# A change to a kernel

A Trainium2 kernel in Tile. Each change is traced through the code before it is run; then its result is given, and at the end why.

## The inputs

From the reference program:

~~~python
D_MODEL = 1024
BATCH = 1
SEQ = 512
DEPTH = 2
N_META = 16
D_ATTN = 512
D_REC = 512
D_MIX = D_ATTN + D_REC
ATTN_HEADS = 4
ATTN_HEAD_DIM = 64
V_HEAD_DIM = 2 * ATTN_HEAD_DIM
ROPE_DIM = ATTN_HEAD_DIM // 4
ROPE_THETA = 500000.0
REC_BLOCKS = 8
REC_BLOCK_DIM = D_REC // REC_BLOCKS
CONV_WIDTH = 4
LRU_C = 8.0
D_FF = -(-8 * D_MODEL // (3 * 256)) * 256
Q_BLOCK = 128
EPS = 1e-6
N_IN = 3 * D_ATTN + 2 * D_REC
CHUNK = 64
QBLOCK = 128
MIX_WIDTH = D_MODEL
HEAD_DIM = 64
CONV_WIDTH_2 = MIX_WIDTH // 4
CONV_K = 3
ATT_WIDTH = (MIX_WIDTH - CONV_WIDTH_2) // 2
DSA_HEADS = ATT_WIDTH // HEAD_DIM
CHK_HEADS = ATT_WIDTH // HEAD_DIM
ROPE_DIM_2 = HEAD_DIM // 4
IDX_HEADS = 8
IDX_DIM = 32
IDX_ROPE_DIM = IDX_DIM // 4
TOPK_MAX = 256
BAND_CHUNKS = 8
REL_CLIP = 128
REL_SIZE = (CHUNK - 1) + REL_CLIP + 1
MEM_LEN = 256
MEM_HEADS = 4
MEM_HEAD_DIM = D_MODEL // MEM_HEADS
D_FF_2 = 4 * D_MODEL
LN_EPS = 1e-5
ALPHA = (2.0 * DEPTH) ** 0.25
BETA = (8.0 * DEPTH) ** -0.25
def setup_inputs(seed=0):
    out = dict(first_inputs(seed))
    for name, value in second_inputs(seed + 1).items():
        if name != "x":
            out[name + "_2"] = value
    return out
def setup_inputs(seed=0):
    import zlib
    import numpy as np
    out = dict(_drawn_inputs(seed))
    spreads = {}
    factors = {'q_norm_g': 3.429, 'k_norm_g': 3.094, 'lambda_q2': 2.729, 'b_rg': 8.0, 'b_ig': 8.0}
    for name, (base, spread) in spreads.items():
        noise = np.random.default_rng([zlib.crc32(name.encode()), seed]).standard_normal(out[name].shape)
        drawn = base * np.exp(spread * noise) if base else spread * noise
        out[name] = __import__('jax').numpy.asarray(drawn.astype(out[name].dtype))
    for name, factor in factors.items():
        out[name] = (out[name] * factor).astype(out[name].dtype)
    return out
~~~

## The kernel

This version passes the check below. Parts that the changes do not touch are left out, as marked.

~~~python
import itertools
import math
from contextlib import ExitStack
import concourse.bass as bass
import concourse.tile as tile
from concourse import mybir
from concourse._compat import with_exitstack
F32 = mybir.dt.float32
F32R = mybir.dt.float32r
BF = mybir.dt.bfloat16
I32 = mybir.dt.int32
AF = mybir.ActivationFunctionType
OP = mybir.AluOpType
AX = mybir.AxisListType
D = 1024
S = 512
NM = 16
T = S + NM
FF1 = 2816
FF2 = 4096
SWAP = [i + 8 if i < 8 else i - 8 if i < 16 else i for i in range(32)]
G_MIX, G_FFN, QG, KG, SUB, CW, CB, BRG, BIG, LRU, RECG, LAM = 0, 8, 16, 17, 18, 19, 35, 39, 43, 47, 51, 55
N_PAR1 = 59
C_ID, C_BLK, C_MASK = 0, 128, 130
C_COS = C_MASK + 240
C_SIN = C_COS + T
C_INV = C_SIN + T
N_CST = C_INV + 4
LN_G, LN_B, CW2 = 0, 24, 48
N_PAR2 = 54
ALPHA = 4.0 ** 0.25
TWO_PI = (6.28125, float.fromhex("0x1.fb4p-10"), 2 * math.pi - 6.28125 - float.fromhex("0x1.fb4p-10"))
SWAP4 = [i + 4 if i < 4 else i - 4 if i < 8 else i for i in range(32)]
RSQRT = (0.7235756368277992, -0.8286977591370136, 0.7162484347877347, -0.6910104446405826)
LOW = -1e30
TAKEN = -3e38
@with_exitstack
def both_blocks(ctx: ExitStack, tc: tile.TileContext, xT, cst, par1, w1in, w1out, w1gu, w1dn, wgate,
                memT, pos, par2, rel, w2in, w2mix, w2mq, w2mkv, w2mo, w2f1, w2f2, out):
    nc = tc.nc
    consts = ctx.enter_context(tc.tile_pool(name="consts", bufs=1))
    wpool = ctx.enter_context(tc.tile_pool(name="w", bufs=1))
    res = ctx.enter_context(tc.tile_pool(name="res", bufs=1))
    psum = ctx.enter_context(tc.tile_pool(name="psum", bufs=1, space=bass.MemoryType.PSUM))
    BANKS = {"mm": 3, "sc": 2, "tr": 1, "av": 1, "bc": 1}
    EXTRA = {"mix1": None, "ff1": None, "mix2": "tr", "cross": "tr", "ff2": None}
    extra, turns = None, {}
    ALL = [(0, 264), (264, 528)]
    REAL = [(16, 528)]
    h = []
    for k in range(8):
        h.append(res.tile([128, T], F32, name=f"h{k}"))
    cs = consts.tile([128, C_COS], F32)
    ct = consts.tile([128, N_CST - C_COS], F32)
    xa = [(res.tile([128, T], F32R, name=f"xh{k}"), res.tile([128, T], F32R, name=f"xl{k}")) for k in range(8)]
    ident = cs[:, C_ID:C_ID + 128]
    blk = cs[:, C_BLK:C_BLK + 2]
    ones = consts.tile([128, 128], F32)
    nc.vector.memset(ones, 1.0 / D)
    one2 = consts.tile([128, 2], F32)
    nc.vector.memset(one2, 1.0)
    ident_b = consts.tile([128, 128], BF)
    mask_b = consts.tile([128, 240], BF)
    cos1, sin1 = ct[:, :T], ct[:, T:2 * T]
    inv = ct[:, 2 * T:]
    def f(ap):
        return ap.bitcast(F32)
    def weight(src, kt=8):
        raw = wpool.tile([128, 8, 128], F32, name="wraw", bufs=3)
        nc.sync.dma_start(raw[:, :kt], src)
        hi = wpool.tile([128, 8, 128], F32R, name="whi", bufs=3)
        nc.scalar.copy(hi[:, :kt], raw[:, :kt])
        lo = wpool.tile([128, 8, 128], F32R, name="wlo", bufs=3)
        nc.vector.tensor_sub(lo[:, :kt], raw[:, :kt], f(hi[:, :kt]))
        return hi, lo
    def mm3(ps, wh, wl, xh, xl, first, last):
        nc.tensor.matmul(ps, wh, xh, start=first, stop=False)
        nc.tensor.matmul(ps, wh, xl, start=False, stop=False)
        nc.tensor.matmul(ps, wl, xh, start=False, stop=last)
    def bank(name):
        n = turns[name] = turns.get(name, 0) + 1
        if name == extra and n % (BANKS[name] + 1) == 0:
            name = "bc"
        return psum.tile([128, 512], F32, name=name, bufs=BANKS[name])
    def share(part):
        nonlocal extra
        extra = EXTRA[part]
    def proj(w, xs, spans):
        got = []
        for a, b in spans:
            ps = bank("mm")
            for k, (xh, xl) in enumerate(xs):
                mm3(ps[:, :b - a], w[0][:, k], w[1][:, k], xh[:, a:b], xl[:, a:b], k == 0, k == len(xs) - 1)
            got.append((ps[:, :b - a], a, b))
        return got
    def split(hi, lo, x):
        nc.scalar.copy(hi, x)
        nc.vector.tensor_sub(lo, x, f(hi))
    def pieces(p, hi, lo, scale):
        nc.scalar.activation(hi, p, AF.Copy, scale=scale)
        nc.vector.scalar_tensor_tensor(lo, p, scale, f(hi), op0=OP.mult, op1=OP.subtract)
    def rsqrt(pool, v, rows, n):
        y = pool.tile([128, 16], F32, name="nwy", bufs=3)
        t = pool.tile([128, 16], F32, name="nwt", bufs=3)
        v, y, t = v[:rows, :n], y[:rows, :n], t[:rows, :n]
        nc.vector.tensor_scalar(y.bitcast(I32), v.bitcast(I32), -0.5, 1597463007.0, op0=OP.mult, op1=OP.add)
        u = pool.tile([128, 16], F32, name="nwu", bufs=3)[:rows, :n]
# ... lines 108 to 115 left out
    def rnorm(pool, xs, a, b, rhs, n, eps):
        c = rhs.shape[1]
        ch = 88 if (b - a) % 88 == 0 else 128
        J = (b - a) // ch
        ps = bank("av")
        for j in range(J):
            for e, x in enumerate(xs):
                nc.tensor.matmul(ps[:ch, 2 * j:2 * j + 2], x[:, a + ch * j:a + ch * j + ch], rhs[:, :2], start=e == 0,
                                 stop=e == len(xs) - 1)
        v = pool.tile([128, 16], F32, name="nwv", bufs=3)
        nc.vector.tensor_scalar(v[:ch, :2 * J], ps[:ch, :2 * J], 1.0 / n, eps, op0=OP.mult, op1=OP.add)
        y = rsqrt(pool, v, ch, 2 * J)
        got = []
        per = J if J * ch <= 512 else J // 2
        if rhs is blk:
            rep = pool.tile([128, 12, 64], F32, name="nrep", bufs=1)
            nc.scalar.copy(rep[:ch, :2 * J], y[:, :, None].to_broadcast([ch, 2 * J, 64]))
        for j0 in range(0, J, per):
            ps = bank("bc")
            for j in range(j0, j0 + per):
                src = rep[:ch, 2 * j:2 * j + 2].rearrange("p a b -> p (a b)") if rhs is blk else \
                    y[:, 2 * j:2 * j + 1].to_broadcast([ch, 128])
                nc.tensor.transpose(ps[:, ch * (j - j0):ch * (j - j0 + 1)], src, ident[:ch, :ch])
            got.append((ps[:, :ch * per], a + ch * j0, a + ch * (j0 + per)))
        return got
    def sumsq(pool, tiles, a, b):
        acc = pool.tile([128, T], F32, name="ss_acc", bufs=1)
        sq = pool.tile([128, T], F32, name="ss_sq", bufs=1)
        for i, t in enumerate(tiles):
            o = sq if i else acc
            nc.gpsimd.tensor_mul(o[:, a:b], t[:, a:b], t[:, a:b])
            if i:
                nc.gpsimd.tensor_add(acc[:, a:b], acc[:, a:b], sq[:, a:b])
        return [acc]
    WOUT = ((0, 1, 2, 3, 4, 5, 6, 7),)
    PAIRS = 3
    TOPK = (1, 2, 3)
    STEPS2 = ('I', 'V', 'i1', 'i2', 'i3', 'Q1', 'Q0', 'K', 'Q2', 'C0', 'd0', 'A00', 'C1', 'A01', 'p', 'A10', 'A11', 'C2', 'v0', 'd2', 'v1', 'p', 'p', 'd3', 'A20', 'd1', 'A21')
    STEPS1 = ("q01", "a0", "q2", "a1", "g01", "q3", "a2", "g2", "a3", "g3")
    QROWS = [(0, 16)] + [(16 + 128 * i, 144 + 128 * i) for i in range(4)]
    KEYS = [128, 256, 384, 512, 528]
    for l in range(2):
        share("mix1")
        lam_init = 0.8 - 0.6 * math.exp(-0.3 * l)
        late = REAL if l == 1 else ALL
        l0 = late[0][0]
        with ExitStack() as lay:
            small = lay.enter_context(tc.tile_pool(name="small", bufs=1))
            par = small.tile([128, N_PAR1], F32)
            nc.sync.dma_start(par, par1[l])
            def col(c):
                return par[:, c:c + 1]
            def prep(gain, a, b):
                for k in range(8):
                    hi, lo = xa[k]
                    nc.scalar.activation(hi[:, a:b], h[k][:, a:b], AF.Copy, scale=col(gain + k))
                    nc.vector.scalar_tensor_tensor(lo[:, a:b], h[k][:, a:b], col(gain + k), f(hi[:, a:b]),
                                                   op0=OP.mult, op1=OP.subtract)
            w0 = None
            if l == 0:
                w0 = weight(w1in[l, 12])
                for k in range(8):
                    nc.sync.dma_start(h[k], xT[k])
                nc.sync.dma_start(cs, cst[:, :C_COS])
                nc.vector.tensor_copy(ident_b, ident)
                nc.vector.tensor_copy(mask_b, cs[:, C_MASK:])
            prep(G_MIX, 0, T)
            if l == 0:
                with tc.tile_pool(name="first", bufs=1) as fp:
                    acc = fp.tile([128, T], F32)
                    for k in range(8):
                        sq = fp.tile([128, T], F32, name="sq", bufs=3)
                        nc.scalar.activation(sq if k else acc, h[k], AF.Square)
                        if k:
                            nc.vector.tensor_add(acc, acc, sq)
                    rows = rnorm(small, [acc], 0, T, one2, D, 1e-6)
            else:
                rows = rnorm(small, sumsq(small, h, 0, T), 0, T, one2, D, 1e-6)
            rbc = small.tile([128, T], F32, name="rbc", bufs=1)
            for p, a, b in rows:
                nc.scalar.copy(rbc[:, a:b], p)
            lt = small.tile([128, 8], F32)
            nc.vector.tensor_mul(lt[:, 0:1], col(LAM), col(LAM + 1))
# ... lines 199 to 205 left out
            gs = small.tile([128, 10], F32)
# ... lines 207 to 209 left out
            lc = small.tile([128, 9, 4], F32)
            L = par[:, LRU:LRU + 4]
# ... lines 212 to 226 left out
            with ExitStack() as mixer:
                actb = mixer.enter_context(tc.tile_pool(name="actb", bufs=1))
                at = mixer.enter_context(tc.tile_pool(name="at", bufs=1))
                with ExitStack() as recs:
                    rec = recs.enter_context(tc.tile_pool(name="rec", bufs=1, side="right"))
                    wg = wpool.tile([128, 8, 128], F32, name="wraw", bufs=3)
                    nc.sync.dma_start(wg, wgate[l])
                    wgh = rec.tile([128, 8, 128], F32R)
                    wgl = rec.tile([128, 8, 128], F32R)
# ... lines 236 to 239 left out
                    for i in range(4):
                        w = weight(w1in[l, 12 + i]) if i or w0 is None else w0
                        xr = rec.tile([128, T + 3], F32, name="xr", bufs=1)
# ... lines 243 to 245 left out
                        xc = rec.tile([128, T], F32, name="xc", bufs=1)
# ... lines 247 to 250 left out
                        xch = rec.tile([128, T], F32R, name="xch", bufs=1)
                        xcl = rec.tile([128, T], F32R, name="xcl", bufs=1)
                        split(xch, xcl, xc)
                        rg = rec.tile([128, T], F32, name="rg", bufs=1)
                        ig = rec.tile([128, T], F32, name="ig", bufs=1)
# ... lines 256 to 263 left out
                        d = rec.tile([128, T], F32, name="d", bufs=1)
# ... lines 265 to 273 left out
                        hh = at.tile([128, T], F32, name=f"hh{i}", bufs=1)
# ... lines 275 to 277 left out
                odd = odds.enter_context(tc.tile_pool(name="odd", bufs=1, side="right"))
                heads, mix = {}, [None] * 8
                def qkv(hd):
                    pool = at if hd % 2 == 0 else odd
                    qs = pool.tile([128, 2, T], F32R, name="qs", bufs=1)
                    k1 = pool.tile([128, 2, T], F32R, name="k1", bufs=1)
                    k2 = pool.tile([128, 2, T], F32R, name="k2", bufs=1)
                    for m, gain, spans in ((4 + hd, col(KG), ALL), (hd, gs[:, 0:1], late)):
                        w = weight(w1in[l, m])
                        raw = at.tile([128, T], F32, name="raw", bufs=3)
                        sq = at.tile([128, T], F32, name="sq", bufs=1)
# ... lines 289 to 298 left out
                        hi = at.tile([128, T], F32R, name="nh", bufs=1)
                        lo = at.tile([128, T], F32R, name="nl", bufs=1)
# ... lines 301 to 310 left out
                    raw = at.tile([128, T], F32, name="raw", bufs=3)
                    for p, a, b in proj(w, xa, ALL):
                        nc.vector.tensor_mul(raw[:, a:b], p, rbc[:, a:b])
                    vh = pool.tile([128, 5, 128], F32R, name="vh", bufs=1)
                    vl = pool.tile([128, 5, 128], F32R, name="vl", bufs=1)
# ... lines 316 to 326 left out
                def attend1(hd):
                    qs, k1, k2, vh, vl = heads[hd]
                    oT = at.tile([128, T], F32, name="oT", bufs=1)
                    sq = at.tile([128, T], F32, name="osq", bufs=1)
                    for grp in range(2):
# ... lines 332 to 334 left out
                        ath = at.tile([128, 5, 272], F32R, name="ath", bufs=1)
                        atl = at.tile([128, 5, 272], F32R, name="atl", bufs=1)
# ... lines 337 to 339 left out
                        for i in tiles:
# ... lines 341 to 345 left out
                            st = at.tile([128, 12], F32, name="st", bufs=3)
                            for c in range(2):
                                p = at.tile([128, T], F32, name="p", bufs=3)
# ... lines 349 to 396 left out
                    hi = actb.tile([128, T], F32R, name=f"bh{hd}")
                    lo = actb.tile([128, T], F32R, name=f"bl{hd}")
                    split(hi[:, l0:], lo[:, l0:], oT[:, l0:])
                    mix[hd] = hi, lo
                def gate(hd):
                    w = weight(w1in[l, 16 + hd])
                    gt = at.tile([128, T], F32, name="raw", bufs=3)
                    for p, a, b in proj(w, xa, late):
                        nc.vector.tensor_mul(gt[:, a:b], p, rbc[:, a:b])
                    nc.scalar.activation(gt[:, l0:], gt[:, l0:], AF.Gelu_apprx_tanh)
                    nc.vector.tensor_mul(hs[hd][:, l0:], hs[hd][:, l0:], gt[:, l0:])
                def recout():
                    rows = rnorm(small, sumsq(small, hs, l0, T), l0, T, one2, 512, 1e-6)
                    t2 = [at.tile([128, 2, T], F32R, name=n, bufs=1) for n in ("qs", "k1", "k2")]
                    t1 = [at.tile([128, 5, 128], F32R, name=n, bufs=1).rearrange("p a b -> p (a b)") for n in ("vh", "vl")]
                    spare = [t[:, e] for t in t2 for e in range(2)] + t1
                    for i in range(4):
                        for p, a, b in rows:
                            nc.vector.scalar_tensor_tensor(hs[i][:, a:b], hs[i][:, a:b], col(RECG + i), p, op0=OP.mult, op1=OP.mult)
                        hi, lo = spare[2 * i], spare[2 * i + 1]
                        split(hi[:, l0:T], lo[:, l0:T], hs[i][:, l0:])
                        mix[4 + i] = hi, lo
                def w_out(ks):
                    for m in range(8):
                        w = weight(w1out[l, m])
                        for a, b in late:
                            ps = bank("mm")
                            for k in ks:
                                mm3(ps[:, :b - a], w[0][:, k], w[1][:, k], mix[k][0][:, a:b], mix[k][1][:, a:b], k == ks[0],
                                    k == ks[-1])
                            nc.vector.tensor_add(h[m][:, a:b], h[m][:, a:b], ps[:, :b - a])
# ... lines 428 to 434 left out
            with ExitStack() as ffn:
                share("ff1")
                ff = ffn.enter_context(tc.tile_pool(name="ff", bufs=1))
                prep(G_FFN, l0, T)
                r2 = small.tile([128, T], F32, name="rbc", bufs=1)
                for p, a, b in rnorm(small, sumsq(small, h, l0, T), l0, T, one2, D, 1e-6):
                    nc.scalar.copy(r2[:, a:b], p)
                f0 = 0
                for nf in (8, 7, 7):
                    ys = []
                    for i in range(nf):
                        wg_ = weight(w1gu[l, 2 * (f0 + i)])
                        sg = ff.tile([128, T], F32, name="sg", bufs=3)
                        for p, a, b in proj(wg_, xa, late):
                            nc.vector.tensor_mul(sg[:, a:b], p, r2[:, a:b])
                        nc.scalar.activation(sg[:, l0:], sg[:, l0:], AF.Silu)
                        wu_ = weight(w1gu[l, 2 * (f0 + i) + 1])
                        su = ff.tile([128, T], F32, name="su", bufs=3)
                        for p, a, b in proj(wu_, xa, late):
                            nc.vector.tensor_mul(su[:, a:b], p, r2[:, a:b])
                        nc.vector.tensor_mul(su[:, l0:], su[:, l0:], sg[:, l0:])
                        hi = ff.tile([128, T], F32R, name=f"yh{i}")
                        lo = ff.tile([128, T], F32R, name=f"yl{i}")
                        split(hi[:, l0:], lo[:, l0:], su[:, l0:])
                        ys.append((hi, lo))
                    for m in range(8):
                        w = weight(w1dn[l, m, :, f0:f0 + nf], nf)
                        for p, a, b in proj(w, ys, late):
                            nc.vector.tensor_add(h[m][:, a:b], h[m][:, a:b], p)
                    f0 += nf
    FULL = [(0, S)]
    HALF = [(0, 256), (256, 512)]
    QT = [(128 * i, 128 * i + 128) for i in range(4)]
    x2 = [(hi[:, :S], lo[:, :S]) for hi, lo in xa]
    def X(k, a, b):
        return h[k][:, NM + a:NM + b]
    def phase(nm, w, xs, evac, head=0, tail=0, after=None):
        def one(ms, spans):
            ws = {}
            for sp in spans:
                for m in ms:
                    if m not in ws:
                        ws[m] = weight(w(m))
                    for p, a, b in proj(ws[m], xs, [sp]):
                        evac(m, p, a, b)
                if after and ms and ms[-1] == nm - 1:
                    after(*sp)
        one(list(range(head)), HALF)
        for m in range(head, nm - tail):
            one([m], FULL)
        one(list(range(nm - tail, nm)), HALF)
    with ExitStack() as blk2:
        sm = blk2.enter_context(tc.tile_pool(name="sm", bufs=1))
        tabs = []
        with tc.tile_pool(name="tab", bufs=1) as tb:
            halfpi = tb.tile([128, 1], F32)
            nc.vector.memset(halfpi, math.pi / 2)
            pi = tb.tile([128, S], I32)
            nc.sync.dma_start(pi, bass.AP(tensor=pos.tensor, offset=pos.offset, ap=[[0, 128], [1, S]]))
            pf = tb.tile([128, S], F32)
            nc.vector.tensor_copy(pf, pi)
            for n in range(2):
                ang = tb.tile([128, S], F32, name="ang")
                tn = tb.tile([128, S], F32, name="tn")
                if n:
                    co = sm.tile([128, S], F32, name="co")
                    si = sm.tile([128, S], F32, name="si")
                else:
                    co, si = cos1[:, :S], sin1[:, :S]
                nc.vector.tensor_scalar(ang, pf, inv[:, 2 * n:2 * n + 1], None, op0=OP.mult)
# ... lines 505 to 512 left out
                nc.scalar.activation(co, ang, AF.Sin, bias=halfpi, scale=-1.0)
                tabs.append((co, si))
        def parts(pool, name, shape=None, **kw):
            return (pool.tile(shape or [128, S], F32R, name=name + "h", **kw),
                    pool.tile(shape or [128, S], F32R, name=name + "l", **kw))
        def rope(p, a, b, tab, swap):
            co, si = tab
            t = sm.tile([128, S], F32, name="rt", bufs=1)
            u = sm.tile([128, S], F32, name="ru", bufs=1)
            nc.vector.stream_shuffle(t[:, a:b], p, swap)
            nc.vector.tensor_mul(u[:, a:b], p, co[:, a:b])
            nc.gpsimd.tensor_mul(t[:, a:b], t[:, a:b], si[:, a:b])
            nc.vector.tensor_add(u[:, a:b], u[:, a:b], t[:, a:b])
            return u[:, a:b]
        class Norm:
            def __init__(self, pool, g, b, xs, store=False):
                self.pool, self.g, self.b, self.xs, self.store = pool, g, b, xs, store
                self.acc = pool.tile([128, S], F32, name="acc")
            def add(self, m, p, a, b, first=True, last=True):
                if first:
                    nc.vector.scalar_tensor_tensor(X(m, a, b), X(m, a, b), ALPHA, p, op0=OP.mult, op1=OP.add)
                else:
                    nc.vector.tensor_add(X(m, a, b), X(m, a, b), p)
                if last:
                    if m == 0:
                        nc.gpsimd.tensor_copy(self.acc[:, a:b], X(m, a, b))
                    else:
                        nc.gpsimd.tensor_add(self.acc[:, a:b], self.acc[:, a:b], X(m, a, b))
            def finish(self, a, b):
# ... lines 542 to 545 left out
                for k in range(8):
                    nc.vector.tensor_sub(X(k, a, b), X(k, a, b), mu)
                    sq = self.pool.tile([128, 256], F32, name=f"nsq{k}")
                    nc.scalar.activation(sq, X(k, a, b), AF.Square)
                    if k % 2 and k < 2 * PAIRS:
                        nc.gpsimd.tensor_add(sq, sq, pairs.pop())
                    pairs.append(sq)
                (rs, _, _), = rnorm(sm, pairs, 0, n, one2, D, 1e-5)
                for k in range(8):
                    bias = par[:, self.b + k:self.b + k + 1]
                    nc.vector.scalar_tensor_tensor(X(k, a, b), X(k, a, b), par[:, self.g + k:self.g + k + 1], rs,
                                                   op0=OP.mult, op1=OP.mult)
                    if self.xs:
                        hi, lo = self.xs[k]
                        nc.scalar.activation(hi[:, a:b], X(k, a, b), AF.Identity, bias=bias)
                        nc.vector.scalar_tensor_tensor(lo[:, a:b], X(k, a, b), bias, f(hi[:, a:b]), op0=OP.add, op1=OP.subtract)
                for k in range(8):
                    nc.scalar.activation(X(k, a, b), X(k, a, b), AF.Identity, bias=par[:, self.b + k:self.b + k + 1])
                    if self.store:
                        nc.sync.dma_start(out[k][:, a:b], X(k, a, b))
        for k in range(8):
            split(x2[k][0], x2[k][1], X(k, 0, S))
        for l in range(2):
            par = sm.tile([128, N_PAR2], F32, name="par2", bufs=2)
            nc.sync.dma_start(par, par2[l])
            share("mix2")
            keep = ExitStack()
            mixp = keep.enter_context(tc.tile_pool(name="mixp", bufs=1, side="right"))
            mixb = parts(mixp, "mb", [128, 6, S])
            mix = [None, None] + [(mixb[0][:, k], mixb[1][:, k]) for k in range(6)]
            with ExitStack() as mixer:
                mx = mixer.enter_context(tc.tile_pool(name="mx", bufs=1))
                dq = mx.tile([128, 6, S], F32R, name="dq")
                dk = parts(mx, "dk")
                dvv = parts(mx, "dvv", [128, 4, 128])
                iw = mx.tile([128, 4, 8], F32, name="iw")
                sc = [mx.tile([128, QT[i][1]], F32, name=f"isc{i}") for i in range(4)]
# ... lines 583 to 585 left out
                idx = idxs.enter_context(tc.tile_pool(name="idx", bufs=1, side="right"))
                iq = idx.tile([128, 8, S], F32R, name="iq")
                ik = idx.tile([128, S], F32R, name="ik")
                nat, chk, ch = {}, {}, None
                def win(m):
                    return w2in[l, m]
                def natural():
                    return parts(mx, "n", bufs=1)
                def transposed(raw, n):
                    ps = bank("tr")
                    for j in range(4):
                        nc.tensor.transpose(ps[:, 128 * j:128 * j + n], raw[:n, QT[j][0]:QT[j][1]], ident[:n, :n])
                    return ps.rearrange("p (j c) -> p j c", j=4)
                def attend(ps, nk, bias, dst):
                    st = mx.tile([128, 4], F32, name="st", bufs=4)
                    p = mx.tile([128, S + 2], F32, name="p", bufs=2)
                    nc.vector.tensor_tensor_reduce(p[:, :nk], ps[:, :nk], bias, scale=-1.0, scalar=3.4e38, op0=OP.add,
                                                   op1=OP.min, accum_out=st[:, 0:1])
                    nc.scalar.activation(p[:, :nk], p[:, :nk], AF.Exp, bias=st[:, 0:1], scale=-1.0, accum_out=st[:, 1:2])
                    nc.vector.reciprocal(st[:, 2:3], st[:, 1:2])
                    nc.scalar.activation(p[:, :nk], p[:, :nk], AF.Copy, scale=st[:, 2:3])
                    turn(p, nk, dst)
                def turn(p, nk, dst):
                    ps = bank("tr")
                    for j in range(nk // 128):
                        nc.tensor.transpose(ps[:, 128 * j:128 * j + 128], p[:, 128 * j:128 * j + 128], ident)
                    split(dst[0], dst[1], ps[:, :nk].rearrange("p (j c) -> p j c", c=128))
                def scores(q, k1, k2, n):
                    ps = bank("sc")
                    n = max(n, 256)
                    nc.tensor.matmul(ps[:, :n], q, k1[:, :n], start=True, stop=False)
                    nc.tensor.matmul(ps[:, :n], q, k2[:, :n], start=False, stop=True)
                    return ps
                def index_in(m, p, a, b):
                    u = rope(p, a, b, tabs[1], SWAP4)
                    if a == 0:
                        nat[m] = natural()
                    hi, lo = nat[m][0][:, a:b], nat[m][1][:, a:b]
                    if m < 2:
                        split(hi, lo, u)
                        for e in range(4):
                            for o, t in ((0, hi), (32, lo), (64, hi), (96, lo)):
                                nc.sync.dma_start(f(iq[o:o + 32, 4 * m + e, a:b]), f(t[32 * e:32 * e + 32]))
                    else:
                        nc.scalar.copy(hi, u)
                        nc.scalar.copy(ik[:64, a:b], u[:64])
                        nc.vector.tensor_sub(ik[64:, a:b], u[64:], f(hi[64:]))
                def I():
                    phase(3, win, x2, index_in)
                def V():
                    w = weight(win(3))
                    raw = sm.tile([128, S], F32, name="rt", bufs=1)
                    for p, a, b in proj(w, x2, FULL):
                        nc.scalar.copy(raw[:72], p[:72])
                    p3 = transposed(raw, 72)
                    for o in (0, 64):
                        split(dvv[0][:, :, o:o + 64], dvv[1][:, :, o:o + 64], p3[:, :, :64])
                    nc.vector.tensor_scalar(iw, p3[:, :, 64:72], 8.0 ** -0.5, None, op0=OP.mult)
                def indexer(i):
                    q0, q1 = QT[i]
                    for hd in range(8):
                        ps = bank("sc")
                        nc.tensor.matmul(ps[:, :q1], iq[:, hd, q0:q1], ik[:, :q1], start=True, stop=True)
                        rl = mx.tile([128, S + 2], F32, name="p", bufs=2)
                        nc.scalar.activation(rl[:, :q1], ps[:, :q1], AF.Relu)
                        if hd:
                            nc.vector.scalar_tensor_tensor(sc[i][:, :q1], rl[:, :q1], iw[:, i, hd:hd + 1], sc[i][:, :q1],
                                                           op0=OP.mult, op1=OP.add)
                        else:
                            nc.vector.tensor_scalar(sc[i][:, :q1], rl[:, :q1], iw[:, i, 0:1], None, op0=OP.mult)
                    nc.gpsimd.memset(sc[i][:64, q1 - 64:q1], LOW)
                def topk(i):
                    n = QT[i][1]
                    for r in range(16):
                        m8 = mx.tile([128, 8], F32, name="m8", bufs=4)
                        nc.vector.max(m8, sc[i][:, :n])
                        nc.vector.match_replace(sc[i][:, :n], m8, sc[i][:, :n], TAKEN)
                        if r % 4 == 3:
                            yield
                    nc.vector.tensor_scalar(sc[i][:, :n], sc[i][:, :n], TAKEN / 2, LOW, op0=OP.is_gt, op1=OP.mult)
                    ready.add(i)
                    yield
                ready = {0}
                bg = itertools.chain(*(topk(i) for i in TOPK))
                def stack(dst, hi, lo):
                    for e in range(2):
                        nc.sync.dma_start(f(dst[e][:64]), f(hi[64 * e:64 * e + 64]))
                        nc.sync.dma_start(f(dst[e][64:]), f(lo[64 * e:64 * e + 64]))
                def K():
                    w = weight(win(4))
                    for p, a, b in proj(w, x2, FULL):
                        split(dk[0], dk[1], rope(p, a, b, tabs[0], SWAP))
                def Q(k):
                    w = weight(win(5 + k))
                    for p, a, b in proj(w, x2, FULL):
                        hi, lo = natural()
                        pieces(rope(p, a, b, tabs[0], SWAP), hi, lo, 0.125)
                        stack([dq[:, 2 * k], dq[:, 2 * k + 1]], hi, lo)
                def dsa(i):
                    while i not in ready:
                        next(bg)
                    q0, q1 = QT[i]
                    for par_ in range(2):
                        r = slice(64 * par_, 64 * par_ + 64)
                        aT = parts(mx, "da", [128, 4, 3, 128])
                        for n in range(3):
                            ps = scores(dq[:, 2 * n + par_, q0:q1], dk[0], dk[1], q1)
                            attend(ps, q1, sc[i][:, :q1], (aT[0][:, :i + 1, n], aT[1][:, :i + 1, n]))
                        ps = bank("av")
                        for j in range(i + 1):
                            mm3(ps[:, :384], dvv[0][:, j], dvv[1][:, j], aT[0][:, j], aT[1][:, j], j == 0, j == i)
                        p3 = ps[r, :384].rearrange("p (n c) -> p n c", n=3)
                        split(mixb[0][r, 0:3, q0:q1], mixb[1][r, 0:3, q0:q1], p3)
                def open_ch():
                    idxs.close()
                    return keep.enter_context(tc.tile_pool(name="ch", bufs=1, side="right"))
                def C(pr):
                    ks = [[ch.tile([128, S], F32R, name=n, bufs=3) for n in ("ck1", "ck2", "cq")] for e in range(2)]
                    w = weight(win(8 + 3 * pr))
                    for p, a, b in proj(w, x2, FULL):
                        hi, lo = natural()
                        split(hi, lo, p)
                        stack([ks[0][0], ks[1][0]], hi, hi)
                        stack([ks[0][1], ks[1][1]], lo, lo)
                    w = weight(win(9 + 3 * pr))
                    for p, a, b in proj(w, x2, FULL):
                        hi, lo = natural()
                        pieces(p, hi, lo, 0.125)
                        stack([ks[0][2], ks[1][2]], hi, lo)
                    w = weight(win(10 + 3 * pr))
                    raw = sm.tile([128, S], F32, name="rt", bufs=1)
                    for p, a, b in proj(w, x2, FULL):
                        nc.scalar.copy(raw, p)
                    cv = parts(mx, "cv", [128, 4, 128], bufs=2)
                    split(cv[0], cv[1], transposed(raw, 128))
                    chk[pr] = ks, cv
                def A(pr, e):
# ... lines 723 to 725 left out
                    bt = mx.tile([128, S], F32, name="bt", bufs=1)
                    nc.sync.dma_start(bt, rel[l, 2 * pr + e])
                    nc.gpsimd.memset(bt[:64, S - 64:], LOW)
                    for g in range(2):
                        aT = parts(mx, "ca", [128, 4, 256], bufs=1)
                        kts = 2 * g + 2
                        for t in aT:
                            nc.gpsimd.memset(f(t[:, kts - 1, 0:128]), 0.0)
                        for z in range(2):
                            i = 2 * g + z
                            q0, q1 = QT[i]
                            ps = scores(q[:, q0:q1], k1, k2, q1)
                            attend(ps, q1, bt[:, S - q1:], [t[:, :i + 1, 128 * z:128 * z + 128] for t in aT])
                            next(bg, None)
                        ps = bank("av")
                        for j in range(kts):
                            mm3(ps[:, :256], cv[0][:, j], cv[1][:, j], aT[0][:, j], aT[1][:, j], j == 0, j == kts - 1)
                        o = slice(256 * g, 256 * g + 256)
                        split(mixb[0][r, 3 + pr, o], mixb[1][r, 3 + pr, o], ps[r, :256])
                def conv(n):
                    u = mx.tile([128, S + 2], F32, name="p", bufs=2)
                    y = sm.tile([128, S], F32, name="rt", bufs=1)
                    nc.gpsimd.memset(u[:, :2], 0.0)
                    w = weight(win(17 + 3 * n))
                    for p, a, b in proj(w, x2, FULL):
                        nc.scalar.copy(u[:, 2:], p)
                    w = weight(win(18 + 3 * n))
                    for p, a, b in proj(w, x2, FULL):
                        nc.vector.tensor_mul(u[:, 2:], u[:, 2:], p)
                    nc.vector.tensor_scalar(y, u[:, 0:S], par[:, CW2 + n:CW2 + n + 1], None, op0=OP.mult)
                    for j in (1, 2):
                        nc.vector.scalar_tensor_tensor(y, u[:, j:j + S], par[:, CW2 + 2 * j + n:CW2 + 2 * j + n + 1], y,
                                                       op0=OP.mult, op1=OP.add)
                    w = weight(win(19 + 3 * n))
                    for p, a, b in proj(w, x2, FULL):
                        nc.vector.tensor_mul(y, y, p)
                    mix[n] = [ch.tile([128, S], F32R, name=t, bufs=3) for t in (("ck1", "ck2") if n else ("cq", "ck2"))]
                    split(mix[n][0], mix[n][1], y)
                run = {"I": I, "V": V, "i": indexer, "K": K, "Q": Q, "d": dsa, "C": C, "A": A, "v": conv,
                       "p": lambda: next(bg, None)}
                for step in STEPS2:
                    if step[0] in "CAv" and ch is None:
                        ch = open_ch()
                    run[step[0]](*(int(c) for c in step[1:]))
            share("cross")
            cross = ExitStack()
            kvp = cross.enter_context(tc.tile_pool(name="kvp", bufs=1))
            mems = ExitStack()
            mp = mems.enter_context(tc.tile_pool(name="mp", bufs=1))
            ln = Norm(mp, LN_G, LN_B, x2)
            phase(8, lambda m: w2mix[l, m], mix, ln.add, tail=3, after=ln.finish)
            mem = [parts(mp, f"mem{k}", [128, 256]) for k in range(8)]
            for k in range(8):
                mr = kvp.tile([128, 256], F32, name="mr", bufs=2)
                nc.sync.dma_start(mr, memT[k])
                split(mem[k][0], mem[k][1], mr)
            mk = [parts(kvp, f"mk{k}", [128, 256]) for k in range(8)]
            mv = parts(kvp, "mv", [128, 2, D])
            for m in range(8):
                w = weight(w2mkv[l, m])
                for p, a, b in proj(w, mem, [(0, 256)]):
                    split(mk[m][0], mk[m][1], p)
            for c in range(4):
                pss = [bank("mm")[:, :256] for _ in range(2)]
                for e in range(2):
                    w = [t.rearrange("p a b -> p (a b)").rearrange("p (a b) -> p a b", b=256) for t in weight(w2mkv[l, 8 + 2 * c + e])]
                    for j, ps in enumerate(pss):
                        for k in range(4):
# ... lines 794 to 796 left out
                for j, ps in enumerate(pss):
                    o = slice(256 * c, 256 * c + 256)
                    split(mv[0][:, j, o], mv[1][:, j, o], ps)
            mems.close()
            keep.close()
            with cross:
                cr = cross.enter_context(tc.tile_pool(name="cr", bufs=1))
                mop = cross.enter_context(tc.tile_pool(name="mop", bufs=1, side="right"))
                mo = [parts(mop, f"mo{k}") for k in range(8)]
                def heads(m, p, a, b):
                    if m % 2 == 0 and a == 0:
                        qs[m] = parts(cr, "mq0", bufs=2)
                        qs[m + 1] = parts(cr, "mq1", bufs=2)
                    pieces(p, qs[m][0][:, a:b], qs[m][1][:, a:b], 1.0 / 16)
                    if m % 2 and b == S:
                        head_(m // 2)
                def head_(hd):
                    aT = parts(cr, "ma", [128, 2, S])
                    for i in range(4):
# ... lines 816 to 820 left out
                        st = cr.tile([128, 4], F32, name="st", bufs=4)
                        p = cr.tile([128, 256], F32, name="p", bufs=3)
# ... lines 823 to 827 left out
                    for e in range(2):
                        ps = bank("av")
                        o = slice(256 * hd + 128 * e, 256 * hd + 128 * e + 128)
                        for j in range(2):
                            mm3(ps, mv[0][:, j, o], mv[1][:, j, o], aT[0][:, j], aT[1][:, j], j == 0, j == 1)
                        split(mo[2 * hd + e][0], mo[2 * hd + e][1], ps)
                qs = {}
                phase(8, lambda m: w2mq[l, m], x2, heads, head=2)
                ln = Norm(mop, LN_G + 8, LN_B + 8, x2)
                phase(8, lambda m: w2mo[l, m], mo, ln.add, tail=3, after=ln.finish)
            with ExitStack() as ffn:
                share("ff2")
                ff = ffn.enter_context(tc.tile_pool(name="ff", bufs=1))
                ln = Norm(ff, LN_G + 16, LN_B + 16, x2 if l == 0 else None, l == 1)
                for part in range(4):
                    ys = [parts(ff, f"y{i}") for i in range(8)]
                    def up(m, p, a, b):
                        r = ff.tile([128, S], F32, name="r", bufs=3)
                        nc.scalar.activation(r[:, a:b], p, AF.Relu)
                        nc.gpsimd.tensor_mul(r[:, a:b], r[:, a:b], r[:, a:b])
                        split(ys[m][0][:, a:b], ys[m][1][:, a:b], r[:, a:b])
# ... lines 849 to 852 left out
def _tiles(w):
    import numpy as np
    L, K, N = w.shape
    return np.ascontiguousarray(w.reshape(L, K // 128, 128, N // 128, 128).transpose(0, 3, 2, 1, 4))
def _values(w):
    import numpy as np
    L, K, N = w.shape
    return np.ascontiguousarray(w.reshape(L, 2, 4, 128, N // 256, 256).transpose(0, 4, 1, 3, 2, 5)).reshape(L, N // 128, 128, 8, 128)
def _cols(v, n):
    L = v.shape[0]
    return v.reshape(L, n, 128).transpose(0, 2, 1)
def _second_in(w):
    import numpy as np
    offs = np.cumsum((0, 256, 256, 256, 384, 64, 64, 256, 32, 8, 384, 384, 384))
    cb, cc, ch, dq, dk, dv, iq, ik, iw, cq, ck, cv = (w[:, :, a:b] for a, b in zip(offs[:-1], offs[1:]))
    got = [iq, ik, ik, ik, ik, dv, iw, np.zeros((2, D, 56), w.dtype), dk, dk, dq]
    for p in range(3):
        got += [t[:, :, 128 * p:128 * p + 128] for t in (ck, cq, cv)]
    for p in range(2):
        got += [t[:, :, 128 * p:128 * p + 128] for t in (cc, ch, cb)]
    return np.concatenate(got, 2)
def kernel(**inputs):
# ... lines 875 to 936 left out
    for name, a in arrays.items():
        args.append(nc.dram_tensor(name, a.shape, mybir.dt.from_np(a.dtype), kind="ExternalInput").ap())
    args.append(nc.dram_tensor("out_0_dram", (8, 128, S), F32, kind="ExternalOutput").ap())
# ... lines 940 to 945 left out
~~~

## The check

Each version is built for the chip and then run in the instruction-level simulator with its race detector on. The run must end, and the outputs must be finite and agree with the reference within bounds. A version can fail by a data race, a semaphore race, a deadlock, NaN or inf, wrong values, a read of memory that it has not written, or a refusal by the build. The simulator fills memory that was never written with NaN and refuses most reads of bytes that still belong to an earlier tile. Tile gives a tile its slot at its first write; tiles of one tag take their slots in the order in which the code first writes them, while other ready work may be reordered; a deadlock over slots is found when the kernel is built.

## Change 1, to the kernel above

~~~diff
--- before.py
+++ after.py
@@ -148,9 +148,9 @@
                 nc.gpsimd.tensor_add(acc[:, a:b], acc[:, a:b], sq[:, a:b])
         return [acc]
     WOUT = ((0, 1, 2, 3, 4, 5, 6, 7),)
-    PAIRS = 3
+    PAIRS, HEAD = 4, (4, 2, 3)
     TOPK = (1, 2, 3)
-    STEPS2 = ('I', 'V', 'i1', 'i2', 'i3', 'Q1', 'Q0', 'K', 'Q2', 'C0', 'd0', 'A00', 'C1', 'A01', 'p', 'A10', 'A11', 'C2', 'v0', 'd2', 'v1', 'p', 'p', 'd3', 'A20', 'd1', 'A21')
+    STEPS2 = ('H', 'I', 'i1', 'i2', 'i3', 'Q1', 'Q0', 'Q2', 'C0', 'd0', 'A00', 'C1', 'A01', 'p', 'A10', 'A11', 'C2', 'v0', 'd2', 'v1', 'p', 'p', 'd3', 'A20', 'd1', 'A21')
     STEPS1 = ("q01", "a0", "q2", "a1", "g01", "q3", "a2", "g2", "a3", "g3")
     QROWS = [(0, 16)] + [(16 + 128 * i, 144 + 128 * i) for i in range(4)]
     KEYS = [128, 256, 384, 512, 528]
@@ -468,21 +468,21 @@
     x2 = [(hi[:, :S], lo[:, :S]) for hi, lo in xa]
     def X(k, a, b):
         return h[k][:, NM + a:NM + b]
+    def products(ms, spans, w, xs, evac, after=None):
+        ws = {}
+        for sp in spans:
+            for m in ms:
+                if m not in ws:
+                    ws[m] = weight(w(m))
+                for p, a, b in proj(ws[m], xs, [sp]):
+                    evac(m, p, a, b)
+            if after:
+                after(*sp)
     def phase(nm, w, xs, evac, head=0, tail=0, after=None):
-        def one(ms, spans):
-            ws = {}
-            for sp in spans:
-                for m in ms:
-                    if m not in ws:
-                        ws[m] = weight(w(m))
-                    for p, a, b in proj(ws[m], xs, [sp]):
-                        evac(m, p, a, b)
-                if after and ms and ms[-1] == nm - 1:
-                    after(*sp)
-        one(list(range(head)), HALF)
+        products(range(head), HALF, w, xs, evac)
         for m in range(head, nm - tail):
-            one([m], FULL)
-        one(list(range(nm - tail, nm)), HALF)
+            products([m], FULL, w, xs, evac)
+        products(range(nm - tail, nm), HALF, w, xs, evac, after)
     with ExitStack() as blk2:
         sm = blk2.enter_context(tc.tile_pool(name="sm", bufs=1))
         tabs = []
@@ -563,8 +563,9 @@
                     nc.scalar.activation(X(k, a, b), X(k, a, b), AF.Identity, bias=par[:, self.b + k:self.b + k + 1])
                     if self.store:
                         nc.sync.dma_start(out[k][:, a:b], X(k, a, b))
-        for k in range(8):
-            split(x2[k][0], x2[k][1], X(k, 0, S))
+        for a, b in HALF:
+            for k in range(8):
+                split(x2[k][0][:, a:b], x2[k][1][:, a:b], X(k, a, b))
         for l in range(2):
             par = sm.tile([128, N_PAR2], F32, name="par2", bufs=2)
             nc.sync.dma_start(par, par2[l])
@@ -617,30 +618,36 @@
                     nc.tensor.matmul(ps[:, :n], q, k2[:, :n], start=False, stop=True)
                     return ps
                 def index_in(m, p, a, b):
-                    u = rope(p, a, b, tabs[1], SWAP4)
-                    if a == 0:
-                        nat[m] = natural()
-                    hi, lo = nat[m][0][:, a:b], nat[m][1][:, a:b]
-                    if m < 2:
-                        split(hi, lo, u)
-                        for e in range(4):
-                            for o, t in ((0, hi), (32, lo), (64, hi), (96, lo)):
-                                nc.sync.dma_start(f(iq[o:o + 32, 4 * m + e, a:b]), f(t[32 * e:32 * e + 32]))
-                    else:
+                    hi, lo = natural()
+                    split(hi, lo, rope(p, a, b, tabs[1], SWAP4))
+                    for e in range(4):
+                        for o, t in ((0, hi), (32, lo), (64, hi), (96, lo)):
+                            nc.sync.dma_start(f(iq[o:o + 32, 4 * m + e]), f(t[32 * e:32 * e + 32]))
+                def head_in(m, p, a, b):
+                    if m == 2:
+                        u = rope(p, a, b, tabs[1], SWAP4)
+                        if a == 0:
+                            nat[0] = natural()
+                        hi = nat[0][0][:, a:b]
                         nc.scalar.copy(hi, u)
                         nc.scalar.copy(ik[:64, a:b], u[:64])
                         nc.vector.tensor_sub(ik[64:, a:b], u[64:], f(hi[64:]))
+                    elif m == 4:
+                        split(dk[0][:, a:b], dk[1][:, a:b], rope(p, a, b, tabs[0], SWAP))
+                    else:
+                        if a == 0:
+                            nat[1] = mx.tile([128, S], F32, name="bt", bufs=1)
+                        raw = nat[1]
+                        nc.scalar.copy(raw[:72, a:b], p[:72])
+                        if b == S:
+                            p3 = transposed(raw, 72)
+                            for o in (0, 64):
+                                split(dvv[0][:, :, o:o + 64], dvv[1][:, :, o:o + 64], p3[:, :, :64])
+                            nc.vector.tensor_scalar(iw, p3[:, :, 64:72], 8.0 ** -0.5, None, op0=OP.mult)
+                def H():
+                    products(HEAD, HALF, win, x2, head_in)
                 def I():
-                    phase(3, win, x2, index_in)
-                def V():
-                    w = weight(win(3))
-                    raw = sm.tile([128, S], F32, name="rt", bufs=1)
-                    for p, a, b in proj(w, x2, FULL):
-                        nc.scalar.copy(raw[:72], p[:72])
-                    p3 = transposed(raw, 72)
-                    for o in (0, 64):
-                        split(dvv[0][:, :, o:o + 64], dvv[1][:, :, o:o + 64], p3[:, :, :64])
-                    nc.vector.tensor_scalar(iw, p3[:, :, 64:72], 8.0 ** -0.5, None, op0=OP.mult)
+                    products((0, 1), FULL, win, x2, index_in)
                 def indexer(i):
                     q0, q1 = QT[i]
                     for hd in range(8):
@@ -671,10 +678,6 @@
                     for e in range(2):
                         nc.sync.dma_start(f(dst[e][:64]), f(hi[64 * e:64 * e + 64]))
                         nc.sync.dma_start(f(dst[e][64:]), f(lo[64 * e:64 * e + 64]))
-                def K():
-                    w = weight(win(4))
-                    for p, a, b in proj(w, x2, FULL):
-                        split(dk[0], dk[1], rope(p, a, b, tabs[0], SWAP))
                 def Q(k):
                     w = weight(win(5 + k))
                     for p, a, b in proj(w, x2, FULL):
@@ -761,7 +764,7 @@
                         nc.vector.tensor_mul(y, y, p)
                     mix[n] = [ch.tile([128, S], F32R, name=t, bufs=3) for t in (("ck1", "ck2") if n else ("cq", "ck2"))]
                     split(mix[n][0], mix[n][1], y)
-                run = {"I": I, "V": V, "i": indexer, "K": K, "Q": Q, "d": dsa, "C": C, "A": A, "v": conv,
+                run = {"H": H, "I": I, "i": indexer, "Q": Q, "d": dsa, "C": C, "A": A, "v": conv,
                        "p": lambda: next(bg, None)}
                 for step in STEPS2:
                     if step[0] in "CAv" and ch is None:
@@ -773,7 +776,7 @@
             mems = ExitStack()
             mp = mems.enter_context(tc.tile_pool(name="mp", bufs=1))
             ln = Norm(mp, LN_G, LN_B, x2)
-            phase(8, lambda m: w2mix[l, m], mix, ln.add, tail=3, after=ln.finish)
+            phase(8, lambda m: w2mix[l, m], mix, ln.add, tail=2, after=ln.finish)
             mem = [parts(mp, f"mem{k}", [128, 256]) for k in range(8)]
             for k in range(8):
                 mr = kvp.tile([128, 256], F32, name="mr", bufs=2)
~~~

### Trace

**Step 1. The hunks.**
- Constants: `PAIRS` 3→4 and a new `HEAD = (4, 2, 3)`. `STEPS2` loses `V` and `K` and gains `H` in front.
- `phase` is rebuilt on a new `products`. It touches weight tags `wraw`, `whi`, `wlo` and PSUM tag `mm`.
- The first fill of `x2` is split into column halves.
- `index_in` now runs at full width for m = 0, 1. `head_in` takes m = 4, 2, 3 in halves and writes `dk`, `ik`, `dvv`, `iw`, with `nat[1]` under tag `bt`.
- `K` and `V` are removed, and the `run` table is changed to match.
- The `w2mix` phase goes from tail 3 to tail 2.

**Step 2. Does `products` call `after` at the same times as the old `one`?**
The old guard was `if after and ms and ms[-1] == nm - 1`. In the new code only the last call receives `after`.
- For w2mix, head 0 and tail 2: m = 0..5 run FULL. Then (0,256) runs m = 6, 7 and calls `finish(0,256)`. Then (256,512) runs m = 6, 7 and calls `finish(256,512)`.
- For w2mo, tail 3 does the same with m = 5, 6, 7.
- With head 0 the first call has an empty range and no `after`, so its loops do nothing. A `range` may be iterated twice, so the second span works.
- A phase with tail 0 and an `after` would now behave differently. The printed calls have none; the ff2 calls are left out. `finish` allocates `[128, 256]` squares, so it is built for halves.

On the printed calls the order agrees.

**Step 3. Can three held weights exceed their slots?**
`HEAD` gives ws entries for 4, 2, 3, made in the first half and read again in the second. Each takes one `whi` and one `wlo`, both with `bufs=3`.
- First half: slots 0, 1, 2 are filled with no fourth request.
- Second half: no `weight` call, since `if m not in ws` is false.
- Then `I` asks for weight 0, whose slot waits for the last matmul of tile 4. That matmul lies earlier in PE order and does not depend on weight 0.

No cycle over these tags.

**Step 4. Do the column tiles match what each branch expects?**
`_second_in` gives iq 256 columns (tiles 0, 1), four copies of ik at 32 (tile 2), dv 64 + iw 8 + zeros 56 (tile 3), and dk twice (tile 4). `head_in` treats 2 as ik, 4 as dk and the rest as tile 3. `Q` still uses 5 + k. The mapping holds.

**Step 5. Half 0 and half 1 of `head_in`, by hand.**
- m = 4, (0,256): `p` is `[128,256]`. `rope` shuffles into `t[:, 0:256]`, multiplies by `co[:, 0:256]` and returns `u[:, 0:256]`. `split` fills `dk[0][:, 0:256]` and `dk[1][:, 0:256]`.
- m = 2: `a == 0` creates `nat[0]`; `hi` columns 0..255 are written on all 128 partitions. `ik[:64]` gets the rounded value, and `ik[64:]` gets `u[64:] - f(hi[64:])`.
- m = 3: `raw` is created and its rows 0..71, columns 0..255, are copied.
- The second half covers 256..511 of each. `nat[0]` is the same tile, because it is assigned only at `a == 0`, and nothing calls `natural()` in between: the m = 4 branch writes `dk` directly.
- At m = 3, b = 512, `transposed(raw, 72)` reads rows 0..71 over all four 128-column ranges, all written by then.

Every byte read has its writer. The `nl` half of `nat[0]` is neither written nor read; since a slot is given at the first write, it takes none.

**Step 6. Could tag `rt` or `bt` lock up?**
`rt` has one slot. If `raw` still lived in `rt`, it would be held from half 0 to half 1 while the second-half `rope` for m = 4 needed the slot. The code says `nat[1] = mx.tile([128, S], F32, name="bt", bufs=1)`, so `raw` sits elsewhere. Within `H`, `rt` and `ru` are each taken and finished per `rope` call before the next first write.

`bt` is next first-written by `A00`, well after `transposed` has read `raw`, and that read depends on nothing in `A`. Shape and dtype equal `A`'s `bt`, so the pool does not grow. This is closed by the `bt` line.

**Step 7. PSUM.**
`proj` takes one `mm` bank per half, evacuated before the third later request needs its slot; no `mm` tile is held across halves. `transposed` takes one `tr` turn in `H`, where `V` took one, still ahead of every other `tr` turn in the part, so the alternation with `bc` keeps its parity. The evacuations are by VectorE and ScalarE; `rope`'s GpSimd multiply takes `t` and `si`, both in SBUF. The Trainium skill's PSUM page says GpSimd cannot touch PSUM, and no new operand breaks that.

**Step 8. `index_in` at full width.**
m = 0: `natural()`, split, then 16 DMAs into `iq[o:o+32, e]`, each `[32, 512]` against `t[32e:32e+32]`, also `[32, 512]`. m = 1 writes heads 4..7. Its `natural()` takes `nh` and `nl` after the DMAs of m = 0 have read them, a wait that Tile places. The old code's FULL span wrote the same bytes. Heads 0..7 are all filled, and the indexer reads `iq[:, hd]` for 0..7.

**Step 9. Consumers of the removed functions.**
`dk` was filled by `K` before `Q2`; now by `H`, before `d0`. `iw` and `dvv` come from `H` before `i1` and `d0`. `run` has an `H` entry, and `STEPS2` names neither `V` nor `K`. `step[1:]` of `H` is empty, matching `H()`. No dangling name remains.

**Step 10. `PAIRS = 4`.**
k = 1 pops sq0, k = 3 pops sq2, k = 5 pops sq4, and k = 7 now pops sq6, as 7 < 8. `pairs` ends with four tiles instead of five, each a sum of two squares, and `rnorm` sums them from `e == 0` to `len(xs) - 1`. The total is the same apart from rounding order. The initial list sits in left-out lines. GpSimd adds SBUF tiles only, and `nsq6` and `nsq7` are separate tags.

**Step 11. `x2` in halves.**
(0,256) and (256,512) for k = 0..7 cover all 512 columns of hi and lo. `H`'s first half reads only columns 0..255, and `I` reads all of them after both halves are written. Tile derives those waits from the accesses.

**Step 12. Weighing.**
No fault was found. The riskiest new access is `raw`, held across two halves; the `bt` tag with its later first use in `A` closes it, and `if b == S` puts the read after both writes. What remains open is rounding at the top-k edges from the regrouped norm sums, and the unseen ff2 calls. The forecast is that the version passes.

Verdict before the run: it passes the check (chance of passing: 91 in 100).

### Result

The version passed the check.

## Why change 1 passed

A near version deadlocked:

~~~text
DeadlockException: Deadlock detected!
Tile cah_13712 (needed by I-13714, InstMemset from kernel.py::733) is waiting for a slot of tag 'cah' (without tag= or offset=, a tile's tag is its name) of pool 'mx' (bufs=1); all of that tag's slots are held by cah_13648.
Tile cal_13713 (needed by I-13715, InstMemset from kernel.py::733) is waiting for a slot of tag 'cal' (without tag= or offset=, a tile's tag is its name) of pool 'mx' (bufs=1); all of that tag's slots are held by cal_13649.
[cut]
~~~

From that version to this one (the hunks that bear on the fault; 4 others are left out):

~~~diff
--- before.py
+++ after.py
@@ -149,7 +149,7 @@
         return [acc]
     WOUT = ((0, 1, 2, 3, 4, 5, 6, 7),)
-    PAIRS, HEADI = 4, 3
+    PAIRS, HEAD = 4, (4, 2, 3)
     TOPK = (1, 2, 3)
-    STEPS2 = ('I', 'V', 'i1', 'i2', 'i3', 'Q1', 'Q0', 'K', 'Q2', 'C0', 'd0', 'A00', 'C1', 'A01', 'p', 'A10', 'A11', 'C2', 'v0', 'd2', 'v1', 'p', 'p', 'd3', 'A20', 'd1', 'A21')
+    STEPS2 = ('H', 'I', 'i1', 'i2', 'i3', 'Q1', 'Q0', 'Q2', 'C0', 'd0', 'A00', 'C1', 'A01', 'p', 'A10', 'A11', 'C2', 'v0', 'd2', 'v1', 'p', 'p', 'd3', 'A20', 'd1', 'A21')
     STEPS1 = ("q01", "a0", "q2", "a1", "g01", "q3", "a2", "g2", "a3", "g3")
     QROWS = [(0, 16)] + [(16 + 128 * i, 144 + 128 * i) for i in range(4)]
@@ -618,28 +619,34 @@
                     return ps
                 def index_in(m, p, a, b):
-                    u = rope(p, a, b, tabs[1], SWAP4)
-                    if a == 0:
-                        nat[m] = natural()
-                    hi, lo = nat[m][0][:, a:b], nat[m][1][:, a:b]
-                    if m < 2:
-                        split(hi, lo, u)
-                        for e in range(4) if b == S else ():
-                            for o, t in ((0, nat[m][0]), (32, nat[m][1]), (64, nat[m][0]), (96, nat[m][1])):
-                                nc.sync.dma_start(f(iq[o:o + 32, 4 * m + e]), f(t[32 * e:32 * e + 32]))
-                    else:
+                    hi, lo = natural()
+                    split(hi, lo, rope(p, a, b, tabs[1], SWAP4))
+                    for e in range(4):
+                        for o, t in ((0, hi), (32, lo), (64, hi), (96, lo)):
+                            nc.sync.dma_start(f(iq[o:o + 32, 4 * m + e]), f(t[32 * e:32 * e + 32]))
+                def head_in(m, p, a, b):
+                    if m == 2:
+                        u = rope(p, a, b, tabs[1], SWAP4)
+                        if a == 0:
+                            nat[0] = natural()
+                        hi = nat[0][0][:, a:b]
                         nc.scalar.copy(hi, u)
                         nc.scalar.copy(ik[:64, a:b], u[:64])
                         nc.vector.tensor_sub(ik[64:, a:b], u[64:], f(hi[64:]))
+                    elif m == 4:
+                        split(dk[0][:, a:b], dk[1][:, a:b], rope(p, a, b, tabs[0], SWAP))
+                    else:
+                        if a == 0:
+                            nat[1] = mx.tile([128, S], F32, name="bt", bufs=1)
+                        raw = nat[1]
+                        nc.scalar.copy(raw[:72, a:b], p[:72])
+                        if b == S:
+                            p3 = transposed(raw, 72)
+                            for o in (0, 64):
+                                split(dvv[0][:, :, o:o + 64], dvv[1][:, :, o:o + 64], p3[:, :, :64])
+                            nc.vector.tensor_scalar(iw, p3[:, :, 64:72], 8.0 ** -0.5, None, op0=OP.mult)
+                def H():
+                    products(HEAD, HALF, win, x2, head_in)
                 def I():
-                    phase(3, win, x2, index_in, head=HEADI)
-                def V():
-                    w = weight(win(3))
-                    raw = sm.tile([128, S], F32, name="rt", bufs=1)
-                    for p, a, b in proj(w, x2, FULL):
-                        nc.scalar.copy(raw[:72], p[:72])
-                    p3 = transposed(raw, 72)
-                    for o in (0, 64):
-                        split(dvv[0][:, :, o:o + 64], dvv[1][:, :, o:o + 64], p3[:, :, :64])
-                    nc.vector.tensor_scalar(iw, p3[:, :, 64:72], 8.0 ** -0.5, None, op0=OP.mult)
+                    products((0, 1), FULL, win, x2, index_in)
                 def indexer(i):
                     q0, q1 = QT[i]
~~~

The risky place is a tile held open across column halves under a tag with one slot. `natural()` takes `nh` and `nl` with `bufs=1`. In `head_in` only m == 2 keeps a tile of these two tags: `nat[0] = natural()` in the first half, written again in the second. Between the two uses, m = 3 fills `raw` under tag `bt`, and m = 4 splits into `dk`, so neither asks for `nh`. The next `natural()` comes in `I`, where each m runs FULL and finishes its DMAs before the next request.

The near version set `HEADI` to 3 and ran `phase(3, win, x2, index_in, head=HEADI)`, so m = 0, 1, 2 ran half by half with `nat[m] = natural()` each. m = 1 asked for `nh` while `nat[0]` still awaited its second half and the DMAs under `if b == S`. That second half needs the single `ru` slot of `rope`, held by m = 1's `u`, whose split waits for `nh`: a cycle. The rule, as the check states it, is that a slot is given at first write, and tiles of one tag in code order.

The printed part of the message names only `cah` and `cal`. They are likely downstream: the memset in `A` needs no data, so its first tile took the slot and could never be released. The printed part does not name `nh`.

On a chip. No chip run of this version is shown, and a pass in the simulator leaves that open.

The trace in hindsight. Step 5 decided it, with "nothing calls `natural()` in between"; step 6 did the same for `raw` by its `bt` tag. Step 3 cleared the three held weights and step 9 the dropped functions. The pass settles, for the simulator, the doubts of step 12 about rounding near the top-k edges and about the unseen ff2 calls. Step 10 left the initial `pairs` list to left-out lines of `finish`, and step 2 left the ff2 calls open. The count of four tiles in step 10 recounts correctly: with `PAIRS = 4` each odd k pops its neighbour, against three sums and two single squares before.

To carry over. When a loop over products is turned to run all of one half before the next, count for each tile kept across halves how many others of its tag are first written in between, against that tag's `bufs`, and include the scratch tiles that its second write needs.
